# A change to a kernel

A Trainium2 kernel in raw Bass. Each change is traced through the code before it is run; then its result is given, and at the end why.

## The inputs

From the reference program:

~~~python
D_MODEL = 1024
BATCH = 1
SEQ = 512
DEPTH = 1
MEM_LEN = 256
HEAD_DIM = 64
ATTN_WIDTH = D_MODEL // 2
N_Q_HEADS = ATTN_WIDTH // HEAD_DIM
N_KV_HEADS = N_Q_HEADS // 4
Q_PER_KV = N_Q_HEADS // N_KV_HEADS
WINDOW = 128
BLOCK = 128
CONV_CH = D_MODEL // 4
CONV_WIDTH = 31
MEM_WIDTH = D_MODEL // 4
N_MEM_HEADS = MEM_WIDTH // HEAD_DIM
MIX_WIDTH = ATTN_WIDTH + CONV_CH + MEM_WIDTH
ROPE_THETA = 500000.0
ROPE_DIM = HEAD_DIM // 4
D_FF = 256 * math.ceil(8 * D_MODEL / 3 / 256)
EPS = 1e-6
Q_COLS = N_Q_HEADS * HEAD_DIM
KV_COLS = N_KV_HEADS * HEAD_DIM
GLU_COLS = 2 * CONV_CH
MQ_COLS = N_MEM_HEADS * HEAD_DIM
IN_COLS = Q_COLS + 2 * KV_COLS + GLU_COLS + MQ_COLS
SPLITS = [Q_COLS, Q_COLS + KV_COLS, Q_COLS + 2 * KV_COLS, Q_COLS + 2 * KV_COLS + GLU_COLS]
DEPTH_2 = 2
N_MIXERS = 2
N_HEADS = 16
N_KV_HEADS_2 = 4
GROUP = N_HEADS // N_KV_HEADS_2
IDX_HEADS = 8
IDX_DIM = 64
TOPK_MAX = 256
Q_BLOCK = 128
ROPE_THETA_2 = 10000.0
CONV_WIDTH_2 = 3
NORM_EPS = 1e-6
def setup_inputs(seed=0):
    out = dict(first_inputs(seed))
    for name, value in second_inputs(seed + 1).items():
        if name != "x":
            out[name + "_2"] = value
    return out
def setup_inputs(seed=0):
    import zlib
    import numpy as np
    out = dict(_drawn_inputs(seed))
    spreads = {}
    factors = {'g_q': 7.972,
     'g_k': 7.877,
     'sinks': 64.0,
     'b_dw': 3.859,
     'g_conv_ln': 2.918,
     'b_conv_ln': 8.0,
     'g_mem': 8.0,
     'g_mq': 8.0,
     'g_mk': 8.0,
     'norm1_g_2': 4.602,
     'norm2_g_2': 7.299,
     'attn_q_norm_g_2': 8.0,
     'attn_k_norm_g_2': 8.0,
     'idx_k_ln_g_2': 8.0,
     'idx_k_ln_b_2': 8.0}
    for name, (base, spread) in spreads.items():
        noise = np.random.default_rng([zlib.crc32(name.encode()), seed]).standard_normal(out[name].shape)
        drawn = base * np.exp(spread * noise) if base else spread * noise
        out[name] = __import__('jax').numpy.asarray(drawn.astype(out[name].dtype))
    for name, factor in factors.items():
        out[name] = (out[name] * factor).astype(out[name].dtype)
    return out
~~~

## The kernel

This version passes the check below. Parts that the changes do not touch are left out, as marked.

~~~python
from contextlib import ExitStack
import math
import numpy as np
import concourse.bass as bass
from concourse import mybir
ALU = mybir.AluOpType
ACT = mybir.ActivationFunctionType
F32 = mybir.dt.float32
F32R = mybir.dt.float32r
BF16 = mybir.dt.bfloat16
I32 = mybir.dt.int32
AX_X = mybir.AxisListType.X
P = 128
T = 512
# ... lines 15 to 19 left out
TT = T // P
# ... lines 21 to 23 left out
RING = 4
LEAD = 3
# ... lines 26 to 29 left out
ADA = 512
# ... lines 31 to 60 left out
class Marks:
    def __init__(self, sem, keys):
        self.sem, self.keys, self.given = sem, list(keys), 0
        self.value = {k: n + 1 for n, k in enumerate(self.keys)}
        assert len(self.value) == len(self.keys)
    def at(self, key):
        assert self.keys[self.given] == key, (key, self.keys[self.given])
        self.given += 1
        return self.sem
def build(nc, A, out):
    ctx = ExitStack()
    with ctx:
        def sem(name):
            return ctx.enter_context(nc.semaphore(name))
# ... lines 75 to 99 left out
        _, outA_lo, outA_hi = stage_memory([("under_outA", 4 * P, F32), ("outA_lo", KC * T, F32R), ("outA_hi", KC * T, F32R)])
# ... lines 101 to 109 left out
        _, ada_turned = stage_memory([("under_turned", 42 * T, F32), ("ada_turned", ADA, F32)])
        _, raw2_hi, raw2_lo = stage_memory([("under_raw2", 28 * T, F32), ("raw2_hi", KC * T, F32R), ("raw2_lo", KC * T, F32R)])
        zc, _, c_sb, tap, y_hi, y_lo = stage_memory([
# ... lines 113 to 137 left out
        def bank(n):
            return ps[:, n * T:(n + 1) * T]
# ... lines 140 to 144 left out
        def f32(ap):
            return ap.bitcast(F32)
# ... lines 147 to 149 left out
        PAIRS_A = [("win", j, b) for j in range(4) for b in range(TT)] + [("mem", j, b) for j in range(2) for b in range(TT)]
        PAIRS_B = [("dsa", j, b) for b in range(TT) for j in range(8)]
        TILES_A = ["g0", "a0", "kA", "g1", "a1", "vA", "qA0", "qA1", "qA2", "qA3", "mq0", "mq1",
                   "mk0", "mk1", "mv0", "mv1"]
        TILES_B = ["ki", "wi", "qi0", "qi1", "qi2", "qi3", "vB0", "vB1", "kB0", "kB1"] + [f"qB{t}" for t in range(8)]
        first_job, at = {}, 0
# ... lines 156 to 167 left out
        w_in = [sem(f"w_in{s}") for s in range(RING)]
# ... lines 169 to 234 left out
        HEADS = [t for t in TILES_A + TILES_B if has_norm(t) or has_rope(t)]
# ... lines 236 to 238 left out
        def step_of_rope(t):
            if t == "ki":
                return 6
            at = (TILES_A if t in TILES_A else TILES_B).index(t)
# ... lines 243 to 246 left out
        ROPES = [t for tiles in (TILES_A, TILES_B) for m in range(len(tiles) + 4) for t in ropes_at(tiles, m)]
# ... lines 248 to 259 left out
        h_roped = Marks(sem("h_roped"), ROPES)
        def ring_of(t):
            mine = [u for u in RINGED if (u in TILES_A) == (t in TILES_A)]
            return mine, mine.index(t)
# ... lines 264 to 270 left out
        def turned(t):
            if t == "qB7":
# ... lines 273 to 281 left out
        def norm_columns(t, which):
            n = [u for u in NORMS if (u in TILES_A) == (t in TILES_A)].index(t)
            hr, count = (hrA if t in TILES_A else hrB), (2 * MT if t[:2] == "mk" else 2 * TT)
            return hr[:, which * 64 + n * 8:which * 64 + n * 8 + count]
        evac = Marks(sem("evac"), [t for t in TILES_A + TILES_B if is_token_major(t) or t == "ki" or t[0] == "g"])
        TURNED = [t for t in TILES_A + TILES_B if is_token_major(t)]
        v_turned = Marks(sem("v_turned"), TURNED)
        v_done = Marks(sem("v_done"), TURNED)
        def tile_bank(t):
            if t in TILES_B:
                return bank(TILES_B.index(t) % 4)
            m = TILES_A.index(t)
# ... lines 294 to 303 left out
        QUERIES = [t for t in TILES_A if is_query(t)], [t for t in TILES_B if is_query(t)]
        PAIRS = PAIRS_A + PAIRS_B
        HALVES = [pair + (half,) for pair in PAIRS for half in range(2)]
        GROUPS = [("a", n) for n in range(len(PAIRS_A) // 2)] + [("b", n) for n in range(len(PAIRS_B) // 2)]
# ... lines 308 to 311 left out
        def group_of(pair):
            return GROUPS[PAIRS.index(pair) // 2]
        def first_pair(group):
            return PAIRS[2 * GROUPS.index(group)]
        def group_places(low, group):
            kind, j, b = first_pair(group)
            turned = bank(7)[:, 0:2 * P]
            if kind == "dsa":
                return ((h_lo if low else h_hi)[:, j * T:(j + 2) * T].rearrange("p (k t) -> p k t", k=2)
                        [:, :, b * P:(b + 1) * P], turned.rearrange("p (k t) -> p k t", k=2))
            return (oA_lo if low else oA_hi)[j if kind == "win" else 6 + j][:, b * P:(b + 2) * P], turned
        def scores_of(pair, n):
            s = 2 * (PAIRS.index(pair) % 2)
            return ps[:, s * T:(s + 2) * T].rearrange("p (h k) -> p h k", h=2)[:, :, 0:n]
        def small2(what, pair):
            at = 4 * what + 2 * (PAIRS.index(pair) % 2)
            return small[:, at:at + 2]
        def small4(what, group):
            at = 16 + 16 * what + 4 * (GROUPS.index(group) % 4)
# ... lines 331 to 336 left out
        u_exp = Marks(sem("u_exp"), HALVES)
        u_turned = Marks(sem("u_turned"), PAIRS)
        u_pt_act = Marks(sem("u_pt_act"), PAIRS)
        SINKS = [g for g in GROUPS if first_pair(g)[0] == "win"]
        s_shift = Marks(sem("s_shift"), [p for p in PAIRS if p[0] == "win"])
        s_exp = Marks(sem("s_exp"), SINKS)
        s_sum = Marks(sem("s_sum"), SINKS)
        o_out = Marks(sem("o_out"), GROUPS)
# ... lines 345 to 353 stand in the diff
        i_sum = Marks(sem("i_sum"), IDX)
        TOPS = []
        for b in range(1, TT):
            TOPS += [(b, "tri")] + [(b, r, s) for r in range(ROUNDS) for s in ("max", "take")] + [(b, "mask")]
        top = Marks(sem("top"), TOPS)
        ROUND_LIST = [(b, r) for b in range(1, TT) for r in range(ROUNDS)]
        TOPS_AT = {8: (0, 1), 9: (4, 1), 10: (5, 2), 11: (4, 1), 12: (0, 2), 13: (3, 0), 14: (3, 0), 15: (3, 0), 16: (3, 0),
                   17: (1, 0)}
        TOP_EARLY = sum(before + between for before, between in TOPS_AT.values())
# ... lines 363 to 386 left out
        def query_column(pair):
            kind, j, b = pair
            return (j + 4 if kind == "mem" else j) * 2 * TT + b * 2
        def turned_and_kept(pair, pT, width):
            n, at = keys_of(pair), 2 * (PAIRS.index(pair) % 2) * width
# ... lines 392 to 396 left out
        def after(eng, marks, key):
            eng.wait_ge(marks.sem, marks.value[key])
# ... lines 399 to 403 left out
        def _(sp):
            def load(first, i, step, src):
                slot, width = first % RING, src.shape[-1]
# ... lines 407 to 439 left out
            def swap_halves(t):
                if t in TILES_A:
                    sp.wait_ge(swaps_cleared, 1)
                if t in RINGED:
# ... lines 444 to 446 left out
                    if t == "qB7":
# ... lines 448 to 453 left out
                for head in range(0, P, HD):
                    for to, of in ((head, head + half), (head + half, head)):
                        sp.dma_start(turned(t)[to:to + half, :], straight(t)[of:of + half, :]).then_inc(rot_sem(t)[0], 16)
            def mixer(tiles, mix, last, weights):
                J = first_job[mix]
                for j in range(len(tiles) + KC):
                    if j < len(tiles):
                        width = KC * 8 if tiles[j] == "wi" else WT
                        if tiles is TILES_B and j in (4, 5):
# ... lines 463 to 466 left out
                    due = [t for t in tiles if has_rope(t) and j == tiles.index(t) + {"q": 7, "k": 10 if t == "ki" else 9}[t[0]]]
# ... lines 468 to 472 left out
            mixer(TILES_B, "mixB", "outB", "w_mix_b")
# ... lines 474 to 482 left out
        def _(pool):
# ... lines 484 to 506 left out
            def split(first):
                slot = first % RING
                pool.wait_ge(w_hi_done, first + 1)
                pool.wait_ge(w_lo_done, first + RING)
                for half in range(2):
                    at = slot * WT + half * WT // 2
                    low = pool.tensor_tensor(w_lo[:, at:at + WT // 2], w_raw[:, at:at + WT // 2],
                                             f32(w_hi[:, at:at + WT // 2]), ALU.subtract)
                low.then_inc(w_lo_done, 1)
            def tables(which, positions, freq, turn):
                pool.wait_ge(ada_sum_done, 8 * ADA_PER_FFN * turn + 4)
                if turn == 2:
                    after(pool, h_roped, "qA3")
# ... lines 520 to 531 left out
                pool.tensor_scalar(tab_two, tab_two, ROUNDER, None, ALU.subtract).then_inc(did("whole"), 1)
                for part, step, before in ((PI_A, "r1", "whole"), (PI_B, "r2", "r1"), (PI_C, "r3", "r2")):
                    stands(before)
                    pool.tensor_scalar(tab_sin, tab_two, part, None, ALU.mult).then_inc(did(step + "p"), 1)
                    stands(step + "p")
                    pool.tensor_tensor(tab_one, tab_one, tab_sin, ALU.subtract).then_inc(did(step), 1)
# ... lines 538 to 541 left out
            for j in range(LEAD):
# ... lines 543 to 548 left out
            def halve_memory(part, done, before):
                after(pool, g_misc, before)
                pool.tensor_tensor(qA[:, 0:part * M], qA[:, 0:part * M], qA[:, part * M:2 * part * M], ALU.add)\
                    .then_inc(g_misc.at(done), 1)
            for j in range(LEAD, len(TILES_A) + KC):
                split(first_job["mixA"] + j)
                if j == 5:
                    pool.wait_ge(stage_in, 32)
                    pool.tensor_tensor(qA[:, :], memx[:, :], memx[:, :], ALU.mult).then_inc(g_misc.at("mem_sq"), 1)
                    halve_memory(4, "mem_sum4", "mem_sq")
                if j == 6:
                    halve_memory(2, "mem_sum2", "mem_sum4")
                    halve_memory(1, "mem_sum", "mem_sum2")
                if j == 11:
                    after(pool, a_misc, "mem_hi")
# ... lines 564 to 569 stand in the diff
            for j in range(LEAD):
                split(first_job["mixB"] + j)
# ... lines 572 to 577 stand in the diff
                    after(pool, i_sum, (1, 5))
                if j == 11:
                    after(pool, i_sum, (2, 1))
                if 15 <= j <= 20:
                    after(pool, h_roped, f"qB{j - 15}")
                split(first_job["mixB"] + j)
            after(pool, h_roped, "qB7")
            ada_steps(2)
        @block.tensor
        def _(pe):
            def product(ready, dest, pairs, first, last):
                for n, ((s_hi, s_lo), (m_hi, m_lo)) in enumerate(pairs):
                    if ready:
                        ready(n)
                    pe.matmul(dest, s_hi, m_hi, start=first and n == 0, stop=False)
                    pe.matmul(dest, s_hi, m_lo, start=False, stop=False)
                    mm = pe.matmul(dest, s_lo, m_hi, start=False, stop=last and n == len(pairs) - 1)
                return mm
            def weights(first, k, width=P):
                at = (first % RING) * WT + k * width
                return w_hi[:, at:at + width], w_lo[:, at:at + width]
            def take(first, i=0, step=4):
                pe.wait_ge(w_lo_done, i * step + (first + 1 + RING))
            def moving(k, lo=0, width=T):
                return h_hi[:, k * T + lo:k * T + lo + width], h_lo[:, k * T + lo:k * T + lo + width]
            def norm_total(n):
                pe.wait_ge(ss_done, (KC + 1) * (n + 1))
                for b in range(TT):
                    mm = pe.matmul(bank(6)[:, b:b + 1], ssum[:, b * P:(b + 1) * P], ones[:, 0:1], start=True, stop=True)
                mm.then_inc(total_done, 1)
            def idle(count):
                for _ in range(count):
                    pe.matmul(bank(7)[:, 0:P], ones[:, :], ones[:, :], start=True, stop=True)
            def norm_spread(n):
# ... lines 612 to 614 left out
                for b in range(TT):
# ... lines 616 to 618 left out
            def first_two(js, n, pairs=1):
# ... lines 620 to 627 left out
                for pair in range(pairs):
                    last = pair == pairs - 1
# ... lines 630 to 644 left out
            def ffn(n):
                J = first_job[f"ffn{n}"]
                N = 2 * n
                def up(i, first=False, normed_first=None):
# ... lines 649 to 659 left out
                    for s in range(2 * RAW_PAIRS.get(N, 1) if first else 2 if normed_first == 0 else 0, 4):
# ... lines 661 to 663 left out
                        ready = (lambda k: pe.wait_ge(h_lo_done, N * KC + k + 1)) if s == normed_first else None
                        product(ready, bank(s), [(weights(J + s, k), moving(k)) for k in range(KC)], True, True)\
# ... lines 666 to 685 left out
            def project(stage, r, ready_sem, ready, hi, lo):
                J = first_job[stage]
                with pe.Fori(0, KC // 4) as i:
                    for s in range(4):
                        pe.wait_ge(x_done, i * 4 + (8 * r + s - 3))
                        take(J + s, i)
                        chunk_ready = (lambda k: pe.wait_ge(ready_sem, ready - KC + k + 1)) if s == 0 else None
                        product(chunk_ready, bank(s), [(weights(J + s, k), (hi[k], lo[k])) for k in range(KC)],
                                True, True)\
                            .then_inc(job_done, 1)
# ... lines 696 to 701 stand in the diff
                        mm.then_inc(job_done, 1)
            def out_rest(stage, r, hi, lo):
                J = first_job[stage]
                for s in range(2, KC):
                    pe.wait_ge(x_done, 8 * r + s - 3)
                    take(J + s)
                    product(None, bank(s % 4), [(weights(J + s, k), (hi[k], lo[k])) for k in range(KC)], True, True)\
                        .then_inc(job_done, 1)
            def freed(tiles, m):
                if m < 4:
                    return
                t = tiles[m - 4] if tiles is TILES_B else tiles[{4: 1, 5: 0}.get(m, m - 2)]
                if is_token_major(t):
                    after(pe, v_done if tiles is TILES_B else evac, t)
                elif t == "ki" or t[0] == "g":
                    after(pe, evac, t)
                elif t[0] == "a":
                    after(pe, glu_done, t)
                elif is_query(t) or t[:2] == "qi":
# ... lines 721 to 723 left out
            def tile_job(tiles, stage, m, n_norm, between):
# ... lines 725 to 727 left out
                ready = (lambda k: pe.wait_ge(h_lo_done, n_norm * KC + k + 1)) if m == 2 else None
# ... lines 729 to 732 left out
                for k in range(KC):
                    if ready:
                        ready(k)
# ... lines 736 to 746 left out
            def turn_tile(tiles, m):
# ... lines 748 to 752 left out
                rows, blocks = (8 if t == "wi" else P), (MT if t[:2] == "mv" else TT)
# ... lines 754 to 757 left out
            def head_sum(t, mats):
# ... lines 759 to 761 left out
                if is_query(t):
# ... lines 763 to 766 left out
                    q = QUERIES[t[1] == "B"].index(t)
                    for b in range(TT):
                        at = q * 2 * TT + b * 2
# ... lines 770 to 777 left out
                for b in range(MT if t[:2] == "mk" else TT):
# ... lines 779 to 782 left out
            def head_spread(t):
# ... lines 784 to 788 left out
                elif h_normed.value[t] > 1:
                    after(pe, h_normed, h_normed.keys[h_normed.value[t] - 2])
                rstd = norm_columns(t, 1)
                for b in range(MT if t[:2] == "mk" else TT):
# ... lines 793 to 797 left out
            def attention(pairs, score, turn, values, sums, std, beside_exp):
                for u in range(len(pairs) + 5):
                    if u == 2:
                        after(pe, a_misc, std)
                        after(pe, u_score, pairs[1])
                        idle(beside_exp)
                    if u < len(pairs):
                        score(pairs[u])
                    if 2 <= u < len(pairs) + 2:
                        turn(pairs[u - 2])
                    if 3 <= u < len(pairs) + 3:
                        values(pairs[u - 3])
                    if u >= 5 and u % 2 == 1:
                        group_turn(group_of(pairs[u - 4]))
                    sums(u)
            def pair_score(pair, q_of, k_of, ident, mask):
                X, n = PAIRS.index(pair), keys_of(pair)
                if X >= 2 and PAIRS[X - 2][0] in ("dsa", "win", "mem"):
                    after(pe, u_exp, PAIRS[X - 2] + (1,))
                to = scores_of(pair, n)
                for half in range(2):
                    rows = slice(half * HD, (half + 1) * HD)
                    mm = pe.matmul(to[:, half, :], q_of(rows), k_of(rows), start=True, stop=mask is None)
                if mask is not None:
                    for half in range(2):
                        mm = pe.matmul(to[:, half, :], ident, mask, start=False, stop=True)
# ... lines 824 to 830 left out
            def pair_turn(pair, p, width, mats):
                X, n = PAIRS.index(pair), keys_of(pair)
                if X >= 1:
                    kept_before(PAIRS[X - 1])
                for half, to in enumerate(turned_places(pair)):
                    after(pe, u_exp, pair + (half,))
                    at = (2 * (X % 2) + half) * width
                    for c in range(n // P):
                        mm = pe.transpose(to[:, c * P:(c + 1) * P], p[:, at + c * P:at + (c + 1) * P], mats[:, 0:P])
# ... lines 840 to 842 left out
            def pair_values(pair, pT, width, values_of):
                X, n = PAIRS.index(pair), keys_of(pair)
                group = group_of(pair)
                G = GROUPS.index(group)
                kept_before(pair)
                if X % 2 == 0 and G >= 1:
                    after(pe, o_norm, GROUPS[G - 1])
# ... lines 850 to 852 left out
                    vs = values_of(half)
                    for c, v in enumerate(vs):
                        mm = pe.matmul(bank(6)[:, slot * HV:(slot + 1) * HV], pT[:, at + c * P:at + (c + 1) * P], v,
                                       start=c == 0, stop=c == len(vs) - 1)
                if X % 2 == 1:
                    mm.then_inc(o_out.at(group), 1)
            def group_turn(group):
# ... lines 860 to 866 stand in the diff
                    mm = pe.transpose(bank(7)[:, c * P:(c + 1) * P], osb[:, at:at + P], mats[:, 0:P])
                mm.then_inc(o_turned.at(group), 1)
            pe.wait_ge(job_done, RING)
            idle(30)
            pe.wait_ge(prep, 1)
            ffn(0)
            first_two(first_job["mixA"], 1)
# ... lines 874 to 897 left out
            def sumsA(u):
# ... lines 899 to 903 left out
                if LATE_TAPS + 9 <= u < LATE_TAPS + 9 + TT:
# ... lines 905 to 908 left out
                    if b == TT - 1:
                        mm.then_inc(p_misc.at("conv_var"), 1)
                if u == len(PAIRS_A) + 2:
                    out_chunk("outA", 0, oA_hi, oA_lo, ("a", 1), True)
                    after(pe, d_misc, "conv_rstd")
                    for b in range(TT):
# ... lines 915 to 920 left out
            def scoreA(pair):
                kind, j, b = pair
                if PAIRS_A.index(pair) == 1:
                    after(pe, d_conv, (LEAVES_BANK[1], 1))
                if b == 0 and kind == "win":
                    after(pe, h_roped, f"qA{j}")
# ... lines 927 to 955 left out
            def index_pair(pair):
                I = IDX.index(pair[0])
                if I == 0:
                    after(pe, h_roped, "ki")
                if pair[0][0] == 1:
                    after(pe, h_roped, f"qi{pair[0][1] // 2}")
# ... lines 962 to 967 left out
            def betweenB(m, part):
                if part == 0 and m == 5:
                    head_spread("ki")
                if part == 0 and TILES_B[m - 2] in h_normed.value and m > 4:
                    head_spread(TILES_B[m - 2])
# ... lines 973 to 976 left out
                if part == 1 and m == 3:
                    turn_tile(TILES_B, 1)
                if part == 0 and is_token_major(TILES_B[m - 1]) and m > 2:
                    turn_tile(TILES_B, m - 1)
                if part == 0 and has_norm(TILES_B[m - 1]):
                    head_sum(TILES_B[m - 1], matsB)
# ... lines 983 to 986 left out
            for m in range(2, len(TILES_B)):
                tile_job(TILES_B, "mixB", m, 3, betweenB)
            betweenB(len(TILES_B), 0)
            def scoreB(pair):
                _, j, b = pair
                n = (b + 1) * P
                if b == 0:
                    after(pe, h_roped, f"qB{j}")
# ... lines 995 to 1000 left out
            def valuesB(pair):
                _, j, b = pair
                pair_values(pair, pTB, T, lambda half: [vB[:, ((j // 4) * 2 * TT + 2 * q + half) * HV:
                                                           ((j // 4) * 2 * TT + 2 * q + half + 1) * HV]
# ... lines 1005 to 1010 left out
            after(pe, h_scaled, "qB7")
# ... lines 1012 to 1020 left out
            for i in range(2):
                for q in range(0 if i else 2, 12):
                    ready = (lambda k: pe.wait_ge(h_lo_done, 5 * KC + k + 1)) if (i, q) == (0, 2) else None
                    pe.wait_ge(role_done[(q - 4) % 3], i * 4 + ((q - 4) // 3 + 3))
                    take(J + q, i, 12)
                    product(ready, bank(q % 4), [(weights(J + q, k), moving(k)) for k in range(KC)], True, True)\
# ... lines 1027 to 1030 left out
        def _(act):
            def split(first, i, step):
                slot = first % RING
                act.wait_ge(w_in[slot], i * (16 * step // RING) + 16 * (first // RING + 1))
                act.wait_ge(job_done, i * step + (first + 1))
                act.activation(chunk(w_hi, slot, WT), chunk(w_raw, slot, WT), ACT.Copy).then_inc(w_hi_done, 1)
            def lead(first, i=0, step=4):
                if first + LEAD < JOBS or step > 4:
                    split(first + LEAD, i, step)
# ... lines 1040 to 1044 left out
            def raw_high(j, gain, n=0):
                act.activation(raw_halves(n)[0][:, bass.ds(j * T, T)], x[:, bass.ds(j * T, T)], ACT.Copy, scale=gain[:, bass.ds(j, 1)])\
                    .then_inc(raw_hi_done, 1)
            def norm(n, shift):
                if n == 0:
                    split(RAW[n] + LEAD, 0, 4)
# ... lines 1051 to 1053 left out
                act.activation(token_std[:, :], bank(6)[:, 0:TT], ACT.Sqrt, bias=tiny[:, 0:1], scale=1.0 / D)\
                    .then_inc(std_done, 1)
                if n:
                    split(RAW[n] + LEAD, 0, 4)
                if n == 0:
                    for early in range(RING, RING + 2):
                        split(RAW[n] + early, 0, 4)
                for k in range(KC):
# ... lines 1062 to 1064 left out
                    else:
                        act.wait_ge(job_done, RAW[n] + 2 * RAW_PAIRS[n] + RING)
# ... lines 1067 to 1078 left out
            def ffn(n, shift, next_gain=None):
                norm(2 * n, shift)
                J = first_job[f"ffn{n}"]
                def up(i, first=False):
                    for s in range(4):
# ... lines 1084 to 1086 left out
                        elif not (first and s == 0):
# ... lines 1088 to 1092 left out
                        elif first and s % 2 == 0 and u < RAW_PAIRS.get(2 * n, 0):
# ... lines 1094 to 1099 left out
                        elif s % 2 == 0:
                            act.wait_ge(job_done, i * 4 + (J + s + 1 + RING))
                            act.wait_ge(hid_done, i * 2 + (F + 1))
                            act.activation(chunk(tmp, u), bank(s), ACT.Silu).then_inc(silu_done, 1)
                        else:
                            act.wait_ge(hid_done, i * 2 + (F + 3))
                            act.activation(hid_hi[:, bass.ds(i * (2 * T) + u * T, T)], chunk(tmp, 2 + u), ACT.Copy)\
                                .then_inc(hid_hi_done, 1)
                def down(i, last):
                    for s in range(8):
                        if not (last and s >= 8 - LEAD):
                            split(J + UP_JOBS + s + LEAD, i, 8)
# ... lines 1112 to 1143 left out
            def head_scale(t, gain, dest):
                if t in RINGED and before_in_ring(t):
                    after(act, h_sin, before_in_ring(t))
                act.activation(dest, tile_bank(t), ACT.Copy, scale=gain).then_inc(h_scaled.at(t), 1)
            def head_gain(t, gain, dest):
# ... lines 1149 to 1151 left out
                act.activation(dest, tile_bank(t)[:, 0:W], ACT.Copy, scale=gain).then_inc(h_gained.at(t), 1)
            def keep_tile(t, m, dest, scale=1.0):
                after(act, v_turned, t)
                of = turn_bank(t)[:, 0:{"mv": M, "wi": TT * 8}.get(t[:2], T)]
                if t != "wi":
                    of = of.rearrange("p (h d) -> p h d", d=HD)
                act.activation(dest, of, ACT.Copy, scale=scale).then_inc(v_done.at(t), 1)
# ... lines 1159 to 1170 left out
            def exp_pair(pair, p, width, qsc):
                X, n = PAIRS.index(pair), keys_of(pair)
# ... lines 1173 to 1180 left out
            def keep_turned(pair, pT, width):
                X, n = PAIRS.index(pair), keys_of(pair)
                after(act, u_turned, pair)
                after_nth(act, o_out, X // 2 - 1)
                act.activation(*turned_and_kept(pair, pT, width), ACT.Copy).then_inc(u_pt_act.at(pair), 1)
            def sink_exp(group):
                after(act, s_shift, PAIRS[2 * GROUPS.index(group) + 1])
                act.activation(small4(0, group), small4(0, group), ACT.Exp).then_inc(s_exp.at(group), 1)
            def group_high(group):
# ... lines 1190 to 1195 stand in the diff
                        keep_turned(pairs[u - 2], pT, width)
                    if u < len(pairs):
                        exp_pair(pairs[u], p, width, qsc)
                        if u % 2 and pairs[u][0] == "win":
                            sink_exp(group_of(pairs[u]))
                    if u >= 5 and u % 2 == 1:
                        group_high(group_of(pairs[u - 4]))
                    others(u)
            act.wait_ge(consts_in, 16)
            act.activation(c_act[:, :], col("c", 0, KC), ACT.Silu).then_inc(prep, 1)
            act.activation(sink8[:, :], col("sinks", 0, 8), ACT.Copy).then_inc(a_misc.at("sink8"), 1)
            def first_high(w):
                act.wait_ge(w_in[w], 16)
                act.activation(chunk(w_hi, w, WT), chunk(w_raw, w, WT), ACT.Copy).then_inc(w_hi_done, 1)
# ... lines 1210 to 1222 left out
            act.wait_ge(job_done, J + 3 + RING)
# ... lines 1224 to 1226 left out
            for m in range(2, len(TILES_A) + 1):
                t = TILES_A[m - 1]
                act.wait_ge(job_done, J + m + RING)
# ... lines 1230 to 1233 left out
                elif t == "kA":
                    head_gain(t, col("g_k"), straight(t))
                elif t[:2] == "mk":
                    head_gain(t, col("g_mk"), chunk(mk, int(t[2]), M))
                elif t in ("vA", "mv0", "mv1"):
# ... lines 1239 to 1242 left out
                    act.activation(features_of(t), tile_bank(t)[:, 0:T if t == "vA" else M], ACT.Copy)\
                        .then_inc(evac.at(t), 1)
                elif t == "g1":
# ... lines 1246 to 1251 left out
                if t == "vA":
                    keep_tile(t, m - 1, values_place(vA, 0, 2 * TT))
# ... lines 1254 to 1259 left out
                if m == 9:
                    after(act, d_misc, ("mem", KC - 1))
                    act.activation(mh_hi[:, :], memx[:, :], ACT.Copy).then_inc(a_misc.at("mem_hi"), 1)
                if m == 13:
                    query_std("A", 8 * len(QUERIES[0]))
            def conv_part(u):
# ... lines 1266 to 1269 left out
                if u == 25:
                    after(act, p_misc, "conv_var")
                    act.activation(hrA[:, 32:32 + TT], bank(5)[:, 0:TT], ACT.Sqrt, bias=tiny[:, 0:1], scale=1.0 / (2 * P))\
# ... lines 1273 to 1278 left out
                if u == 27:
                    for c in range(2):
                        after(act, a_misc, f"conv_y{c}")
                        act.activation(oA_hi[4 + c], chunk(conv, c), ACT.Copy).then_inc(g_hi.at(f"c{c}"), 1)
# ... lines 1283 to 1292 left out
            for m in range(2, len(TILES_B) + 1):
                t = TILES_B[m - 1]
                act.wait_ge(job_done, J + m + RING)
# ... lines 1296 to 1299 left out
                elif t[:2] == "kB":
                    head_gain(t, col("g_k2"), straight(t))
                elif t == "wi":
# ... lines 1303 to 1305 left out
                else:
                    act.activation(features_of(t), tile_bank(t), ACT.Copy).then_inc(evac.at(t), 1)
                if m < len(TILES_B):
# ... lines 1309 to 1314 left out
                if t[:2] == "vB":
                    keep_tile(t, m - 1, values_place(vB, int(t[2]) * 2 * TT, 2 * TT))
# ... lines 1317 to 1320 left out
                for b, h in index_step(m):
                    n = (b + 1) * P
                    I = IDX.index((b, h))
# ... lines 1324 to 1334 left out
            for i in range(2):
                for q in range(12):
# ... lines 1337 to 1342 left out
                    elif role == 0:
                        act.wait_ge(job_done, i * 12 + (J + q + 1 + RING))
                        act.wait_ge(z_done, i * 4 + (l + 1))
                        act.activation(chunk(c_sb, l % 2), bank(q % 4), ACT.Copy).then_inc(c_done, 1)
                    if role == 2:
                        act.wait_ge(y_done, i * 4 + (l + 3))
                        act.activation(y_hi[:, bass.ds(i * (4 * T) + l * T, T)], chunk(tap, l % 2), ACT.Copy).then_inc(y_hi_done, 1)
# ... lines 1350 to 1352 left out
        def _(dve):
            def split(first, i=0, step=4):
                slot = first % RING
                dve.wait_ge(w_hi_done, i * step + (first + 1))
                dve.tensor_tensor(chunk(w_lo, slot, WT), chunk(w_raw, slot, WT), f32(chunk(w_hi, slot, WT)),
                                  ALU.subtract).then_inc(w_lo_done, 1)
# ... lines 1359 to 1369 left out
            def update_x(r, j, b, gates, job, i, step):
                dve.wait_ge(job_done, i * step + (job + 1 + RING))
# ... lines 1372 to 1374 left out
            def raw_low(r, j, gain):
                hi, lo = raw_halves(r)
                dve.wait_ge(raw_hi_done, j + (KC * r + 1))
                dve.scalar_tensor_tensor(lo[:, bass.ds(j * T, T)], x[:, bass.ds(j * T, T)], gain[:, bass.ds(j, 1)],
                                         f32(hi[:, bass.ds(j * T, T)]), ALU.mult, ALU.subtract).then_inc(raw_lo_done, 1)
# ... lines 1380 to 1391 left out
            def norm(n, gain, shift):
# ... lines 1393 to 1403 left out
                if n == 0:
# ... lines 1405 to 1407 left out
                    dve.wait_ge(job_done, 2 + RING)
# ... lines 1409 to 1439 left out
            def ffn(n, gain, shift, gates, next_gain=None):
# ... lines 1441 to 1471 left out
                def up(i, modulation, first=False, totals=False):
                    for s in range(4):
# ... lines 1474 to 1488 left out
                        elif raw and s % 2 == 0:
                            dve.wait_ge(h_lo_done, KC * (2 * n + 1))
                            dve.wait_ge(job_done, J + s + 1 + RING)
                            dve.tensor_tensor(chunk(tmp, u), bank(s), ssum[:, :], ALU.mult).then_inc(gate_scaled, 1)
                        elif raw:
                            dve.wait_ge(job_done, J + s + 1 + RING)
# ... lines 1495 to 1506 left out
                        elif s % 2:
                            dve.wait_ge(job_done, i * 4 + (J + s + 1 + RING))
# ... lines 1509 to 1515 left out
                def down(i, last):
                    for s in range(8):
                        if last and n in (1, 2) and 8 - LEAD <= s < 10 - LEAD:
                            shift_through(2 * n + 1, s - (8 - LEAD))
                        if not (last and (n != 2 and s >= 8 - LEAD or s == 7)):
                            split(J + UP_JOBS + s + LEAD, i, 8)
# ... lines 1522 to 1528 left out
                        if last and n == 2 and s == 7:
                            split(J + UP_JOBS + s + LEAD, i, 8)
# ... lines 1531 to 1551 left out
            def project(stage, r, gates, next_gain):
                J = first_job[stage]
                clear_sum(r)
                for i in range(KC // 4):
                    for s in range(4):
                        if stage == "outC" or i * 4 + s + LEAD >= KC:
                            if i * 4 + s + LEAD == KC:
                                dve.wait_ge(w_lo_done, J + KC + RING)
                            if r >= 4 and i * 4 + s + LEAD in (KC, KC + 1):
                                shift_through(r, i * 4 + s + LEAD - KC)
# ... lines 1562 to 1587 left out
            def head_rope(t, rop, dest):
                before = ROPES.index(t) - 1
                after(dve, h_scaled if t in RINGED else h_normed, t)
                after_nth(dve, h_roped, before)
# ... lines 1592 to 1595 left out
                dve.tensor_tensor(dest, chunk(rop, 0), chunk(rop, 1), ALU.add).then_inc(h_roped.at(t), 1)
# ... lines 1597 to 1605 left out
            def pair_max(pair, qns):
# ... lines 1607 to 1623 left out
                group, second = group_of(pair), PAIRS.index(pair) % 2
# ... lines 1625 to 1629 left out
                dve.tensor_tensor(small4(0, group)[:, 2 * second:2 * second + 2], sink, shift, ALU.add)\
                    .then_inc(s_shift.at(pair), 1)
            def keep_turned(pair, pT, width):
                X = PAIRS.index(pair)
# ... lines 1634 to 1636 left out
            def group_norm(group, osb):
                G = GROUPS.index(group)
                out_ = bank(6)[:, 0:4 * HV].rearrange("p (u d) -> p u d", d=HV)
                total, inverse = small4(0, group), small4(1, group)
                after(dve, o_out, group)
                if first_pair(group)[0] == "win":
                    after(dve, s_exp, group)
                    dve.tensor_tensor(total, total, out_[:, :, HD:HV].rearrange("p u d -> p (u d)"), ALU.add)\
                        .then_inc(s_sum.at(group), 1)
                    after(dve, s_sum, group)
                    dve.reciprocal(inverse, total).then_inc(o_inv.at(group), 1)
                else:
                    dve.reciprocal(inverse, out_[:, :, HD:HV].rearrange("p u d -> p (u d)")).then_inc(o_inv.at(group), 1)
                after(dve, o_inv, group)
                after_nth(dve, o_turned, G - 2)
                dve.tensor_tensor(osb[:, (G % 2) * 2 * P:(G % 2 + 1) * 2 * P].rearrange("p (u d) -> p u d", d=HD),
                                  out_[:, :, 0:HD], inverse.unsqueeze(2).to_broadcast([P, 4, HD]), ALU.mult)\
                    .then_inc(o_norm.at(group), 1)
            def group_low(group):
                after(dve, g_hi, group)
                to, of = group_places(True, group)
                high, _ = group_places(False, group)
                dve.tensor_tensor(to, of, f32(high), ALU.subtract).then_inc(g_lo.at(group), 1)
            def attention(pairs, qns, pT, width, osb, others):
                for u in range(len(pairs) + 5):
                    if u < len(pairs):
# ... lines 1663 to 1669 stand in the diff
            dve.memset(tiny[:, 0:1], EPS).then_inc(w_lo_done, RING)
            dve.memset(tiny[:, 1:2], math.pi / 2).then_inc(hid_done, 2)
            dve.memset(top8[:, 5:6], 0.0).then_inc(hid_lo_done, 2)
            dve.memset(top8[:, 6:7], 0.0).then_inc(tap_done, 4)
            dve.memset(top8[:, 7:8], 0.0).then_inc(y_lo_done, 2)
            dve.memset(flat[:, 0:KC], 0.0).then_inc(ada_sum_done, 4)
            dve.memset(flat[:, KC:2 * KC], 0.5).then_inc(ada_turn_done, 1)
            dve.memset(flat[:, 2 * KC:3 * KC], 1.0).then_inc(ada_done, 1)
# ... lines 1678 to 1694 left out
            dve.wait_ge(job_done, J + 1 + RING)
# ... lines 1696 to 1713 left out
            for m in range(2, len(TILES_A) + 1):
                t = TILES_A[m - 1]
                if t == "a0":
                    a0 = glu[:, PAD_A:PAD_A + T]
                    dve.wait_ge(job_done, J + m + RING)
# ... lines 1719 to 1722 left out
                    ones_beside(vA, 2 * TT)
                    ones_beside(mv, 4 * MT).then_inc(d_misc.at("onesA"), 1)
                if t == "a1":
                    after(dve, evac, "g1")
                    dve.wait_ge(job_done, J + m + RING)
# ... lines 1728 to 1753 left out
            def conv_part(u):
# ... lines 1755 to 1764 left out
                if u == 26:
                    after(dve, a_misc, "conv_std")
                    dve.reciprocal(hrA[:, 64 + 32:64 + 32 + TT], hrA[:, 32:32 + TT]).then_inc(d_misc.at("conv_rstd"), 1)
# ... lines 1768 to 1771 left out
                if u == 28:
                    for c in range(2):
                        after(dve, g_hi, f"c{c}")
                        dve.tensor_tensor(oA_lo[4 + c], chunk(conv, c), f32(oA_hi[4 + c]), ALU.subtract)\
                            .then_inc(g_lo.at(f"c{c}"), 1)
# ... lines 1777 to 1783 left out
            dve.wait_ge(job_done, J + 2 + RING)
            dve.tensor_tensor(kraw[:, :], bank(0), ssum[:, :], ALU.mult).then_inc(d_misc.at("ki_scaled"), 1)
            dve.tensor_tensor(relu[0:8, 0:T], bank(1)[0:8, :], ssum[0:8, :], ALU.mult).then_inc(d_misc.at("wi_scaled"), 1)
            def index_sum(b, h):
                n = (b + 1) * P
                I = IDX.index((b, h))
# ... lines 1790 to 1814 left out
            ones_beside(vB, 4 * TT).then_inc(d_misc.at("onesB"), 1)
            narrow("B", matsB, ident16B, mask16B)
            done = 0
            for m in range(2, len(TILES_B) + 1):
# ... lines 1819 to 1822 left out
                n = "ki" if m == 4 else TILES_B[m - 2]
# ... lines 1824 to 1827 left out
                for r in ropes_at(TILES_B, m):
                    head_rope(r, ropB, ki[:, :] if r == "ki" else
# ... lines 1830 to 1854 left out
            for i in range(2):
                for q in range(12):
                    if i or q:
                        lead(J + q, i, 12)
                    if (i, q) == (0, 0):
                        dve.wait_ge(job_done, J + 2 + RING)
# ... lines 1861 to 1866 left out
                    if role == 1:
                        dve.wait_ge(c_done, i * 4 + (l + 3))
                        dve.wait_ge(job_done, i * 12 + (J + q + 1 + RING))
# ... lines 1870 to 1886 left out
                    if role == 2:
                        dve.wait_ge(job_done, i * 12 + (J + q + 1 + RING))
# ... lines 1889 to 1892 left out
                        dve.tensor_tensor(y_lo[:, at], y, f32(y_hi[:, at]), ALU.subtract).then_inc(y_lo_done, 1)
# ... lines 1894 to 1988 left out
~~~

## The check

Each version is built for the chip and then run in the instruction-level simulator with its race detector on. The run must end, and the outputs must be finite and agree with the reference within bounds. A version can fail by a data race, a semaphore race, a deadlock, NaN or inf, wrong values, a read of memory that it has not written, or a refusal by the build. The simulator fills memory that was never written with NaN and refuses most reads of bytes that still belong to an earlier tile.

## Change 1, to the kernel above

~~~diff
--- before.py
+++ after.py
@@ -345,9 +345,16 @@
         o_inv = Marks(sem("o_inv"), GROUPS)
         o_norm = Marks(sem("o_norm"), GROUPS)
         o_turned = Marks(sem("o_turned"), GROUPS)
+        def low_by_pool(group):
+            return group[0] == "b" and first_pair(group)[2] < TT - 1
+        def kept_turned(group):
+            at = (GROUPS.index(group) % 2) * T
+            return ropB[:, at:at + 2 * P]
+        g_kept = Marks(sem("g_kept"), [g for g in GROUPS if low_by_pool(g)])
+        g_low = Marks(sem("g_low"), [g for g in GROUPS if low_by_pool(g)])
         G_ORDER = GROUPS[:len(PAIRS_A) // 2] + ["c0", "c1"] + GROUPS[len(PAIRS_A) // 2:]
         g_hi = Marks(sem("g_hi"), G_ORDER)
-        g_lo = Marks(sem("g_lo"), G_ORDER)
+        g_lo = Marks(sem("g_lo"), [g for g in G_ORDER if not (g in GROUPS and low_by_pool(g))])
         IDX = [(b, h) for b in range(1, TT) for h in range(8)]
         i_score = Marks(sem("i_score"), IDX)
         i_relu = Marks(sem("i_relu"), IDX)
@@ -564,6 +571,14 @@
                     for k in range(4):
                         low = pool.tensor_tensor(chunk(mh_lo, k), chunk(memx, k), f32(chunk(mh_hi, k)), ALU.subtract)
                     low.then_inc(mem_low, 1)
+            def turned_lows():
+                for group in GROUPS:
+                    if low_by_pool(group):
+                        after(pool, g_kept, group)
+                        to, _ = group_places(True, group)
+                        high, _ = group_places(False, group)
+                        kept = kept_turned(group).rearrange("p (k t) -> p k t", k=2)
+                        pool.tensor_tensor(to, kept, f32(high), ALU.subtract).then_inc(g_low.at(group), 1)
             after(pool, h_roped, "qA3")
             ada_steps(1)
             tables("tabB", "positions_2", col("freq_b"), 2)
@@ -572,6 +587,8 @@
             pool.wait_ge(x_done, 32)
             pool.dma_start(matsB[:, :], A["mats"]).then_inc(stage_in, 16)
             for j in range(LEAD, len(TILES_B) + KC):
+                if j == len(TILES_B) + RING:
+                    turned_lows()
                 if j == 9:
                     after(pool, h_roped, "qi3")
                 if j == 10:
@@ -696,6 +713,8 @@
             def out_chunk(stage, k, hi, lo, ready, first=False, last=False):
                 J = first_job[stage]
                 after(pe, g_lo, ready)
+                if ready == ("b", 12):
+                    after(pe, g_low, ("b", 11))
                 for s in range(2):
                     mm = product(None, bank(s), [(weights(J + s, k), (hi[k], lo[k]))], first, last)
                     if last:
@@ -860,7 +879,9 @@
                 G = GROUPS.index(group)
                 osb, mats = (osbA, matsA) if group[0] == "a" else (osbB, matsB)
                 after(pe, o_norm, group)
-                if G >= 1:
+                if G >= 1 and low_by_pool(GROUPS[G - 1]):
+                    after(pe, g_kept, GROUPS[G - 1])
+                elif G >= 1:
                     after(pe, g_lo, GROUPS[G - 1])
                 for c in range(2):
                     at = (2 * (G % 2) + c) * P
@@ -1190,6 +1211,13 @@
                 after(act, o_turned, group)
                 to, of = group_places(False, group)
                 act.activation(to, of, ACT.Copy).then_inc(g_hi.at(group), 1)
+                if low_by_pool(group):
+                    if group == ("b", 0):
+                        after(act, h_roped, "qB7")
+                    before = [g for g in GROUPS[:GROUPS.index(group)] if low_by_pool(g)]
+                    if len(before) >= 2:
+                        after(act, g_low, before[-2])
+                    act.activation(kept_turned(group), bank(7)[:, 0:2 * P], ACT.Copy).then_inc(g_kept.at(group), 1)
             def attention(pairs, p, width, pT, qsc, others):
                 for u in range(len(pairs) + 5):
                     if 2 <= u < len(pairs) + 2:
@@ -1663,7 +1691,7 @@
                         pair_max(pairs[u], qns)
                     if u >= 4 and u % 2 == 0 and u - 4 < len(pairs):
                         group_norm(group_of(pairs[u - 4]), osb)
-                    if u >= 6 and u % 2 == 0:
+                    if u >= 6 and u % 2 == 0 and not low_by_pool(group_of(pairs[u - 6])):
                         group_low(group_of(pairs[u - 6]))
                     others(u)
             dve.memset(ones[:, :], 1.0).then_inc(job_done, RING)
~~~

### Trace

1. Hunks in order.
- Marks: `g_kept` and `g_low` are added for groups where `low_by_pool` holds. `g_lo` loses those keys. `kept_turned` places 2P columns in `ropB` at `(G % 2) * T`.
- Pool: `turned_lows()` writes the `h_lo` places from `ropB` and `h_hi`.
- Pool loop: the call stands at `j == len(TILES_B) + RING`, before that trip's `split`.
- PE `out_chunk`: an extra wait on `g_low` b11 when `ready == ("b", 12)`.
- PE `group_turn`: the wait before bank 7 is rewritten becomes `g_kept` where the previous group is Pool's.
- ACT `group_high`: a second copy from bank 7 into `ropB`, with waits on `h_roped` qB7 and an older `g_low`.
- DVE `attention`: `group_low` is skipped for those groups.

2. Counts. `PAIRS_A` has 16 + 8 = 24 pairs, so there are 12 "a" groups. `PAIRS_B` has 4 * 8 = 32 pairs, so 16 "b" groups, and b0 has G = 12. The pair index of bn is 2n with b inside it equal to n // 4. `low_by_pool` holds for b0 to b11. DVE keeps b12 to b15.

3. Marks order. `at` asserts the order of issue. ACT issues `g_kept` for b0 to b11 in order, once each. Pool's loop over `GROUPS` gives `g_low` in the same order. DVE gives `g_lo` as a0 to a11, c0, c1, b12 to b15, which is the filtered list. No assertion fires on the printed calls.

4. Is a `ropB` slot overwritten before Pool has read it? For bn, `before` has n entries and `before[-2]` is b(n-2), the last user of slot n % 2. b0 and b1 have no such wait and need none. b2 waits for `g_low` b0 (value 1), b7 waits for b5 (value 6), b11 waits for b9 (value 10). Slot reuse is ordered.

5. Is `ropB` still in use by the rope? `head_rope` ends with `dve.tensor_tensor(dest, chunk(rop, 0), chunk(rop, 1), ALU.add).then_inc(h_roped.at(t), 1)`, the last read of both chunks. ACT waits for `h_roped` qB7 at b0, and qB7 is the last tile of `TILES_B`. Later groups follow on the same ACT queue. Whether another attention buffer shares the bytes of `ropB` is in omitted allocation lines.

6. Can that qB7 wait hang? ACT reaches it at u = 5, after `exp_pair(pairs[5])`. PE itself needs qB7 for pair j = 7 at u = 7, so DVE must rope it before `pair_max(7)`. Score 6 needs `u_exp` of pair 4, given at u = 4. Values of pair 3 need its kept transpose, issued by u = 5. SP swaps qB7 at j = 17 + 7 = 24, and the weight slot of job 24 was last used by job 20. Pool handles job 20 at j = 20, where the only rope it waits for is qB5. That trip precedes `turned_lows`, so Pool's new waits do not stand in front of the rope. This possible cycle is not formed by the printed lines.

7. Is Pool's call placed so that it is reached? `len(TILES_B)` is 18, so the call is at j = 22 of `range(3, 26)`. Jobs 18 to 21 of the mixB numbering are outB jobs 0 to 3; their splits come first. ACT's split of job 22 waits for outB job 0, which completes after attention, so placing the call before split 22 is necessary.

8. Split 21 is the delicate one. Pool needs `pool.wait_ge(w_hi_done, first + 1)` for job 21, supplied by ACT. ACT's own requirement, `act.wait_ge(job_done, i * step + (first + 1))`, is met when job 17, the last tile, is done. That is before attention. If ACT issued that split only after attention, Pool would stop at j = 21 while ACT stopped at b2 on `g_low` b0: a deadlock. The ACT lines after `if m < len(TILES_B):` and before the attention call are left out, as is ACT's project. No printed line places split 21 late, but none places it early either. The risk stays open.

9. Bank 7. Before, ACT and DVE both read it and `g_lo` freed it. Now ACT reads it twice in order, and `g_kept` rides on the second copy. b1 to b12 wait for the predecessor's `g_kept`. b0 waits for `g_lo` a11, since a11 is not Pool's; b13 waits for `g_lo` b12. DVE no longer reads the bank for b0 to b11, so no reader is left uncovered.

10. Does Pool see `h_hi`? The write of `to` is the ACT copy before the `g_kept` copy. ACT is a strict FIFO per the Trainium skill's TensorE page; FIFO issue alone is not a statement about completion. The simulator's handling must accept an increment on the later of two ACT instructions. The kernel relies on a trailing increment for earlier writes on other engines, as in `low.then_inc(w_lo_done, 1)` after two Pool halves. On ACT both instructions pass through one pipeline in order and both cover 256 columns. This is a small residual risk.

11. Operands. Pool touches `ropB`, `h_hi` and `h_lo`, all SBUF. The Trainium skill's PSUM page says GpSimd cannot touch PSUM, and the ACT copy exists to respect that. The view `p (k t) -> p k t` with k = 2 gives [128, 2, 128] on all three operands. The output is the same F32R place that DVE wrote. The low part is still the turned value minus `h_hi`, so the values do not change if `ropB` is fp32; its declaration is omitted.

12. Readers of `h_lo`. Chunk k of outB spans all four token blocks, so its ready group is at least b12. With ready b12, PE waits for `g_lo` b12 and `g_low` b11 (value 12), covering all Pool writes because Pool runs `turned_lows` in order after each `g_kept`. Later chunks follow on PE. Those chunks precede `job_done` of outB job 0, so later writers of `h_lo`, `h_hi` or `ropB` bytes gated by that job are behind Pool. The exact calls for outB are omitted; a key among b0 to b11 would no longer be in `g_lo`, but a full-width chunk cannot use one.

13. Removed wait. DVE loses `after(dve, g_hi, group)` for twelve groups. `group_norm` guards `osb` with `o_turned` of G-2 and bank 6 with `o_out`; it does not lean on `g_hi`. `small4` slots rotate over 4 groups within DVE for "b".

14. Weighing. Slot reuse, bank 7 and the reader of `h_lo` all close on printed waits. The riskiest new access is Pool's read of `ropB`, closed by `after(pool, g_kept, group)` and, for reuse, by `after(act, g_low, before[-2])`. The main way to fail would be a deadlock through ACT's split of job 21, which the printed lines do not establish; hidden aliasing of `ropB` comes second. The forecast is that the version passes, with moderate confidence.

Verdict before the run: it passes the check (chance of passing: 62 in 100).

### Result

The version deadlocked.

~~~text
DeadlockException: Deadlock detected!
simulate(): machine quiescent with 9 timeline(s) still parked — deadlock:
  Core 0: ACT waits for PL, PL waits for ACT.
  The program has branches, so an instruction said to be still to come may never run.
  Core 0: ACT is stuck at I-8123 (Activation, kernel.py:1220): g_low (Sem196) is 0 and must be >= 1. PL I-1261 (TensorTensor, kernel.py:581) would add 1, but comes 3 instructions after I-1257, where PL is stuck; 11 more instructions would add to it.
  Core 0: PL is stuck at I-1257 (EventSemaphore, just before kernel.py:520): w_hi_done (Sem114) is 197 and must be >= 198. ACT I-8343 (Activation, kernel.py:1057) would add 1, but comes 141 instructions after I-8123, where ACT is stuck; 68 more instructions would add to it.
  Core 0: SP is stuck at I-454 (DMACopy, kernel.py:415): w_lo_done (Sem115) is 201 and must be >= 202. PL I-1259 (TensorTensor, kernel.py:520) would add 1, but comes 2 instructions after I-1257, where PL is stuck; 92 more instructions would add to it.
  Core 0: DVE is stuck at I-11171 (TensorReduce, kernel.py:1646): u_score (Sem180) is 36 and must be >= 37. PE I-4463 (Matmult, kernel.py:842) would add 1, but comes 16 instructions after I-4443, where PE is stuck; 19 more instructions would add to it.
  Core 0: PE is stuck at I-4443 (EventSemaphore, just before kernel.py:858): u_pt_a
~~~

## Trying a fix

Step 8 found this cycle. ACT stands at `g_low` 0 of 1; Pool stands in the `split` just before `turned_lows`, at `w_hi_done` 197 of 198, which ACT gives 141 instructions later. Pool must run `turned_lows` before split 21, so `LEAD` replaces `RING`.

~~~diff
--- before.py
+++ after.py
@@ -588,5 +588,5 @@
             pool.dma_start(matsB[:, :], A["mats"]).then_inc(stage_in, 16)
             for j in range(LEAD, len(TILES_B) + KC):
-                if j == len(TILES_B) + RING:
+                if j == len(TILES_B) + LEAD:
                     turned_lows()
                 if j == 9:
~~~

At j = 21 Pool now reaches `turned_lows` with split 20 behind it, which ACT had already fed, so `g_low` b0 can come and ACT can pass b2. Split 21 was already held until ACT had left the attention, so moving it behind Pool's subtractions should starve nothing. The remaining risk is a race or wrong values in groups that the deadlock hid, through hidden sharing of `ropB`; the waits for reuse and for outB look complete. Chance of passing: 85 in 100.

The patched version passed the check.

The run confirms the cure: with `turned_lows` ahead of split 21 the cycle is gone, and no race or wrong value showed behind it; it was not run on a chip. No added wait and no part of the change is given up; Pool's split 21 now follows the twelve subtractions. "Must" is too strong: issuing ACT's split 21 before b2 could also break the cycle. That this split follows all of attention rests on left-out lines.

## Why change 1 failed

ACT and Pool each issue their queue in program order, so a block placed behind a split inherits that split's wait. Before the change DVE made these low parts, and ACT did not need Pool's low parts in attention, so Pool could stand at split 21 harmlessly. These are ordinary semaphore waits, and the Trainium skill's hang page names unsatisfiable waits as a cause, so a chip would hang too (not run).

The trace in hindsight. Step 8 had the cycle and left it open; step 14 then counted it as not established.

Step 8 noted that the `job_done` need of ACT's split 21 is met before attention, and it rightly kept the place of issue as a separate question. That place could be estimated from `LEAD = 3`, `split(first + LEAD, i, step)` and the guard `if m < len(TILES_B):`. The last guarded m is 17, so offset 20 is likely the last split before attention; the guarded body is not printed. One more ahead would need a lead of `RING`, which is what the call's place assumed.

Step 7 used the `job_done` condition to justify a call before split 22 and did not ask where ACT issues split 21.

The other worries, hidden sharing of `ropB` in step 14 and the trailing ACT increment in step 10, concern lines that the patched version keeps, and it passed.

To carry over. When one engine's new block is placed among lookahead jobs and another engine waits for it, find where that other engine issues its half of every job queued before the block. Compare the placement with the real lead (`LEAD`), not the ring size.
